# A change to a kernel

A Trainium2 kernel in raw Bass. Each change is traced through the code before it is run; then its result is given, and at the end why.

## The inputs

From the reference program:

~~~python
D_MODEL = 1024
BATCH = 1
SEQ = 512
DEPTH = 1
DEC_BATCH = 8
DEC_SEQ = 1
PAST_LEN = 1024
PAGE_SIZE = 128
HEAD_DIM = 64
POOL_WINDOWS = (2, 4, 8, 16)
POOL_WIDTH = D_MODEL // 4
POOL_GROUP = POOL_WIDTH // len(POOL_WINDOWS)
POOL_STATE = max(POOL_WINDOWS) - 1
NSA_WIDTH = D_MODEL // 2
NSA_HEADS = NSA_WIDTH // HEAD_DIM
NSA_KV_HEADS = 2
NSA_REP = NSA_HEADS // NSA_KV_HEADS
N_BRANCH = 3
CMP_BLOCK = 32
CMP_STRIDE = 16
CMP_HIDDEN = 2 * HEAD_DIM
SEL_BLOCK = 64
SEL_TOPK = 16
CMP_PER_SEL = SEL_BLOCK // CMP_STRIDE
WINDOW = 512
FORCE_BONUS = 1000.0
MEM_LEN = 256
MEM_WIDTH = D_MODEL - POOL_WIDTH - NSA_WIDTH
MEM_HEADS = 4
MEM_HEAD_DIM = MEM_WIDTH // MEM_HEADS
ROPE_DIM = HEAD_DIM // 4
ROPE_THETA = 500000.0
N_EXPERT_GROUPS = 4
EXPERTS_PER_GROUP = 8
TOP_K_INNER = 2
EXPERT_FF = 512
Q_BLOCK = 128
N_KV_SLOTS = 4
NSA_KV_WIDTH = N_BRANCH * 2 * NSA_KV_HEADS * HEAD_DIM
GATE_WIDTH = NSA_HEADS * N_BRANCH
EPS = 1e-6
~~~

The reference program's inputs, by name, type and shape:

~~~text
x_prompt: float32 [1, 512, 1024]
x_sample: float32 [8, 1, 1024]
cache_kv: float32 [1, 80, 128, 4, 2, 64]
cache_win: float32 [1, 8, 512, 2, 2, 64]
state_pool: float32 [1, 8, 15, 256]
cache_mem_kv: float32 [1, 8, 256, 2, 4, 64]
page_table: int32 [8, 8]
mem_prompt: float32 [1, 256, 1024]
g_attn: float32 [1, 1024]
w_in: float32 [1, 1024, 1816]
g_q: float32 [1, 64]
g_k: float32 [1, 3, 64]
pe_cmp: float32 [1, 2, 32, 64]
w_cmp1: float32 [1, 2, 2048, 128]
w_cmp2: float32 [1, 2, 128, 64]
w_pool: float32 [1, 4, 64, 64]
s_pool: float32 [1, 256]
g_mem: float32 [1, 1024]
w_mem_kv: float32 [1, 1024, 512]
g_mq: float32 [1, 64]
g_mk: float32 [1, 64]
g_mix: float32 [1, 1024]
w_out: float32 [1, 1024, 1024]
g_ffn: float32 [1, 1024]
w_router1: float32 [1, 1024, 4]
b_router1: float32 [1, 4]
w_router2: float32 [1, 1024, 4, 8]
b_router2: float32 [1, 4, 8]
w_gate: float32 [1, 4, 8, 1024, 512]
w_up: float32 [1, 4, 8, 1024, 512]
w_down: float32 [1, 4, 8, 512, 1024]
~~~

## The kernel

This version passes the check below. Parts that the changes do not touch are left out, as marked.

~~~python
from contextlib import ExitStack
import concourse.bass as bass
from concourse import mybir
F32 = mybir.dt.float32
BF16 = mybir.dt.bfloat16
I32 = mybir.dt.int32
U32 = mybir.dt.uint32
ALU = mybir.AluOpType
ACT = mybir.ActivationFunctionType
AX = mybir.AxisListType
P = 128
D = 1024
KD = D // P
T = 512
NB = 8
# ... lines 16 to 18 left out
R, G = 4, 2
# ... lines 20 to 27 left out
TILES = T // P
ROWS = [P] * TILES + [NB]
# ... lines 30 to 33 left out
ORDER = [0, 1, NB] + list(range(2, NB))
# ... lines 35 to 37 left out
ZW = 1816
# ... lines 39 to 41 left out
NEXP = 32
FF = 512
KF = FF // P
CAP = 64
NTOK = T + NB
NOVER = (2 * NTOK) // (CAP + 1)
NTILE = NEXP + NOVER
QMAX = (NTOK - 1) // CAP
UNIT = KD * FF
# ... lines 51 to 56 left out
C_SIN = C_COS + 5 * 8
C_UP = C_SIN + 5 * 8
C_ONE = C_UP + P
C_RG = C_ONE + P
# ... lines 61 to 64 left out
C_EI = C_E8 + 8
C_TOK = C_EI + 64
C_CAP = C_TOK + TILES + 1
C_SEL = C_CAP + QMAX
C_HALF = C_SEL + 16 * NB
C_LAST = C_HALF + 1
# ... lines 71 to 77 stand in the diff
BW = C_PDG + 4 * NB
def constants():
    import numpy as np
    c = np.zeros((P, CW), np.float32)
# ... lines 82 to 99 left out
        before = ((tout + P - tin < win) & (tout + P - tin > 0)) / np.float32(win)
# ... lines 101 to 130 left out
    def then(self, ins):
        self.n += 1
        ins.then_inc(self.sem, 1)
        self.eng.wait_ge(self.sem, self.n)
class Kernel:
    def __init__(self, nc, ins, outs):
        self.nc, self.ins, self.outs = nc, ins, outs
# ... lines 138 to 141 left out
    def sem(self, name, stack):
        self.n_sems += 1
        s = self.nc.alloc_semaphore(f"{name}_{self.n_sems}")
# ... lines 145 to 152 left out
    def c(self, at, n, rows=P):
        return self.consts[0:rows, at:at + n]
    def front_parts(self, sizes):
        parts, at = [], 0
        for n in sizes:
            parts.append(self.front[:, at:at + n])
            at += n
        return parts
    def project(self):
# ... lines 162 to 176 left out
        xin = [xin2[:, 0, :], xin2[:, 1, :], self.w_b[:, 6 * ZW:6 * ZW + D]]
        gstat = self.w_b[:, 6 * ZW + D:6 * ZW + D + n_items * NG].rearrange("p (t n) -> p t n", n=NG)
        S = lambda n: self.sem(n, st)
# ... lines 180 to 184 left out
        ms_ready, rms_ready, sq_ready, gms_ready, grms_ready, z_done, stored = (S(n) for n in (
# ... lines 186 to 188 left out
        self.norm_done, self.turned_x, self.z_made, self.z_kept, self.heads_done, self.stored = xn_ready, xT_in_psum, z_in_psum, z_ready, z_done, stored
# ... lines 190 to 197 left out
        done = lambda t: sum(chunks[:t])
# ... lines 199 to 202 left out
        def sync(sp):
            sp.dma_start(xin[0][0:rows[0], :], xs[0]).then_inc(x_in[0], 16)
# ... lines 205 to 207 left out
            sp.dma_start(xin[1][0:rows[1], :], xs[1]).then_inc(x_in[1], 16)
            for j in range(4):
                sp.dma_start(early[:, 2 * j:2 * j + 2, :] if j < 3 else late[:, :, :], I["w_in"].rearrange("(p k) n -> p k n", k=KD)[:, 2 * j:2 * j + 2, :]).then_inc(win_in, 16)
                if j == 0:
                    sp.dma_start(g_head[:, :], I["g_head"].partition_broadcast(P)).then_inc(head_in, 16)
                    sp.dma_start(xin[2][0:rows[2], :], xs[2]).then_inc(x_in[2], 16)
            for t in range(3, n_items):
                sp.wait_ge(xn_ready, t - 2)
                sp.dma_start(xin[t % 3][0:rows[t], :], xs[t]).then_inc(x_in[t % 3], 16)
            for j in range(2):
                sp.wait_ge(z_done, j + 1)
                sp.dma_start(O["mem_p"][j * P:(j + 1) * P, :], memz[:, j, :]).then_inc(stored, 16)
            sp.wait_ge(stored, 32)
# ... lines 221 to 260 left out
        def vector(dve):
# ... lines 262 to 276 left out
            def heads(t):
# ... lines 278 to 290 left out
                last = nc.vector.tensor_tensor(buf, buf, g_head[0:r, V0 - Q0:V0 - Q0 + w] if t < first else g_head[0:r, 0:w], ALU.mult)
# ... lines 292 to 302 left out
                for j, (a, b) in enumerate(((x1, cos), (x2, sin), (x2, cos), (x1, sin))):
                    last = nc.vector.tensor_tensor(rot[:, j, :, :], a, b, ALU.mult)
# ... lines 305 to 403 left out
    def stream(self):
        nc, I, O = self.nc, self.ins, self.outs
        st = ExitStack()
        S = lambda n: self.sem(n, st)
# ... lines 408 to 410 left out
        xk, KsT, KwT, KmT, gxk, _, xv, gxv, _, Q, Qm, w2, w2pad, imp, scb, sst, kTn, gat, g64, hbias, zb, _, winK, memK = self.front_parts(
# ... lines 412 to 436 left out
        ps, z = self.ps, self.z
# ... lines 438 to 445 left out
        place = {s: j for j, s in enumerate(ORDER)}
# ... lines 447 to 707 left out
        def tensor(pe):
# ... lines 709 to 741 left out
            def compress(j, q, taps):
                if taps[0] == 0:
                    last = ORDER[3 * j + 2]
# ... lines 745 to 874 left out
    def project_and_stream(self, st):
# ... lines 876 to 878 left out
        def _(dve):
# ... lines 880 to 882 left out
        def _(sp):
# ... lines 884 to 886 left out
        def _(pool):
# ... lines 888 to 890 left out
        def _(act):
# ... lines 892 to 894 left out
        def _(pe):
            project[4](pe)
            stream[4](pe)
# ... lines 898 to 905 stand in the diff
        self.mkT = mkT.rearrange("p (a n) -> p a n", a=2)
        self.xin4 = xin.rearrange("p (j n) -> p j n", j=2)
        self.rms = rms.rearrange("p (j n) -> p j n", j=2)
        self.state, self.cols = state, cols
        self.w_pool = w_pool.rearrange("p (a d) -> p a d", a=2)
# ... lines 911 to 922 stand in the diff
        sp.dma_start(self.state[0:NB * STATE, :], I["state_pool"]).then_inc(self.mix_consts_in, 16)
        with self.nc.allow_non_contiguous_dma("1280 gains"):
            for a, n, src in ((KD, 2, 2 * D), (0, KD, 0)):
                sp.dma_start(self.cols[:, a:a + n], I["mix_rows"][src:src + n * P].rearrange("(k p) -> p k", p=P)).then_inc(self.cols_in, 16)
        for i in range(2):
            sp.dma_start(self.rows4[i], I["x"][OUT_ORDER[i] * P:OUT_ORDER[i] * P + P, :]).then_inc(self.x4_in[i], 16)
        sp.dma_start(self.rows_g, I["mix_rows"][D:].partition_broadcast(P)).then_inc(self.wout_in, 16)
        for j in range(2):
            sp.dma_start(self.w_out[:, 4 * j:4 * j + 4, :], I["w_out"].rearrange("(k p) n -> p k n", k=KD)[:, 4 * j:4 * j + 4, :]).then_inc(self.wout_in, 16)
        sp.dma_start(self.w_router, I["w_router"].rearrange("(p k) n -> p k n", k=KD)).then_inc(self.wout_in, 16)
    def attend(self):
        nc, I, O = self.nc, self.ins, self.outs
        st = ExitStack()
        S = lambda n: self.sem(n, st)
        ps, z = self.ps, self.z
# ... lines 938 to 940 left out
        mT, mz, mkT, gate, stt, rms, cols, sqT = self.mT, self.mz, self.mkT, self.gate, self.stt, self.rms, self.cols, self.sqT
# ... lines 942 to 946 left out
        bands, state, w_pool = self.bands, self.state, self.w_pool
# ... lines 948 to 955 left out
        (r_in_psum, rT_a, rT_d, y_in_psum, y_out, y_squared, s_in_psum, os_out, rs_out, ys_in_psum, ys_out) = (S(n) for n in (
            "r_in_psum", "rT_a", "rT_d", "y_in_psum", "y_out", "y_squared", "s_in_psum", "os_out", "rs_out", "ys_in_psum", "ys_out"))
# ... lines 958 to 980 left out
        for t in range(TILES):
            base, n, more, k = units.index((t, "cmp", range(R))), R // fit[t], R // fit[t + 1] + 1 if t + 1 < TILES else 0, t + 2
# ... lines 983 to 1004 left out
        def sync(sp):
            sp.dma_start(self.bands, I["bands"]).then_inc(self.bands_in, 16)
            for j in range(2):
                sp.dma_start(mz[:, j, :], O["mem_p"][j * P:(j + 1) * P, :]).then_inc(mz_in, 16)
            self.load_mix(sp)
        def gpsimd(pool):
            def square(a):
                pool.wait_ge(ssq_in_psum, a + 1)
                if a == 0:
                    pool.wait_ge(os_out, 1)
                    pool.wait_ge(ys_out, 1)
                    nc.gpsimd.tensor_tensor(sqT[:, :, 0:NB], mT[:, :, T:NTOK], mT[:, :, T:NTOK], ALU.mult).then_inc(squared, 1)
# ... lines 1017 to 1027 left out
        def tensor(pe):
# ... lines 1029 to 1036 left out
            def score(u):
# ... lines 1038 to 1042 left out
                last = {}
# ... lines 1044 to 1062 left out
                last[0].then_inc(scores, 1)
# ... lines 1064 to 1188 left out
        def vector(dve):
# ... lines 1190 to 1229 left out
            def factor(u):
# ... lines 1231 to 1233 left out
                total, f = stt[:, u % 6, 2, 0:2 * n], stt[:, u % 6, 3, 0:2 * n]
# ... lines 1235 to 1244 left out
                else:
# ... lines 1246 to 1248 left out
                    nc.vector.tensor_tensor(fj, fj, gate[:, t, c:c + 2 * n].rearrange("p (n j) -> p j n", j=2), ALU.mult).then_inc(factors, 1)
# ... lines 1250 to 1253 left out
                else:
                    nc.vector.tensor_tensor(pr, pr, f[:, n:2 * n].unsqueeze(2).broadcast_to([P, n, w]), ALU.mult).then_inc(weighed_d, 1)
# ... lines 1256 to 1265 left out
            def sample_raw():
                dve.wait_ge(s_in_psum, 1)
                nc.vector.tensor_copy(rT[:, :, T:NTOK], ps[:, 7, half:half + 2 * NB].rearrange("p (a n) -> p a n", a=2)).then_inc(rs_out, 1)
                nc.vector.tensor_copy(mT[:, 2:KD, T:NTOK], ps[:, 7, half + 32:half + 32 + 6 * NB].rearrange("p (k n) -> p k n", k=6)).then_inc(os_out, 1)
# ... lines 1270 to 1323 left out
        def scalar(act):
            act.wait_ge(gclamp, 1)
            nc.scalar.activation(gate[:, :, :], gate[:, :, :], ACT.Exp, scale=-1.0).then_inc(gexp, 1)
# ... lines 1327 to 1359 left out
            def out(t):
                act.wait_ge(valued, end_of[t] + 1)
                nc.scalar.copy(mT[:, 2:6, t * P:t * P + P], ps[:, 6, :].rearrange("p (k n) -> p k n", k=4))
                nc.scalar.copy(mT[:, 6:8, t * P:t * P + P], ps[:, 7, 0:256].rearrange("p (k n) -> p k n", k=2)).then_inc(o_out, 1)
# ... lines 1364 to 1372 left out
            for a in range(2):
                act.wait_ge(y_in_psum, a + 1)
                nc.scalar.activation(mT[:, a, 0:T], ps[:, 6 + a, :], ACT.Copy, scale=cols[:, KD + a:KD + a + 1]).then_inc(y_out, 1)
                nc.scalar.activation(sqT[:, 4 * a:4 * a + 4, :].rearrange("p k n -> p (k n)"), ps[:, 6 + a, :], ACT.Square, scale=cols[:, KD + a:KD + a + 1]).then_inc(y_squared, 1)
# ... lines 1377 to 1399 left out
    def mix(self):
        nc, I, O = self.nc, self.ins, self.outs
        st = ExitStack()
        S = lambda n: self.sem(n, st)
        ps = self.ps
        NT = TILES + 1
        mT, w_out, w_router, rows_g = self.mT, self.w_out, self.w_router, self.rows_g
        wout_in, x_in = self.wout_in, self.x4_in
        valued, p_turned, o_out, normed, NV = self.attend_sems
        h = xin = self.rows4
        hn = self.area[:, 0:2 * D].rearrange("p (j n) -> p j n", j=2)
# ... lines 1411 to 1440 stand in the diff
                t = OUT_ORDER[i]
                sp.dma_start(xin[i][0:ROWS[t], :], I["x"][t * P:t * P + ROWS[t], :]).then_inc(x_in[i], 16)
            between = [(6, 7), (0, 1), (2,), (), ()]
            for i, t in enumerate(OUT_ORDER):
                r = ROWS[t]
# ... lines 1446 to 1453 left out
                sp.dma_start(self.hn_dram[t * P:t * P + r, :], hn[0:r, i % 2, :]).then_inc(stored[i % 2], 16)
                sp.dma_start(O["y"][t * P:t * P + r, :], h[i][0:r, :]).then_inc(stored[i % 2], 16)
            for u in (4, 9):
                self.load_unit(sp, u)
            sp.wait_ge(stored[0], 32 * ((NT + 1) // 2))
            sp.wait_ge(stored[1], 32 * (NT // 2))
            sp.wait_ge(l_in_psum, NT)
            self.load_unit(sp, 8)
            sp.wait_ge(l_out, NT)
# ... lines 1463 to 1470 stand in the diff
            pool.wait_ge(stored[1], 32 * (NT // 2))
            pool.wait_ge(l_in_psum, NT)
            for p in range(2):
                self.gather(pool, p)
        def tensor(pe, last_ssq):
            ident = lambda n: self.consts[0:n, C_ID:C_ID + n]
            def out_proj(i):
                t = OUT_ORDER[i]
                r, b = ROWS[t], 2 * (i % 2)
# ... lines 1480 to 1482 left out
                if i >= 2:
                    pe.wait_ge(h_read, i - 1)
# ... lines 1485 to 1504 left out
            def router(i):
                r = ROWS[OUT_ORDER[i]]
                pe.wait_ge(hT_ready, i + 1)
                if i >= 2:
                    pe.wait_ge(l_out, i - 1)
# ... lines 1510 to 1512 left out
            def stay_awake(n):
                for _ in range(n):
                    nc.tensor.matmul(ps[:, 3, :], self.c(C_ONE, P), self.consts[:, 0:512], start=True, stop=True)
# ... lines 1516 to 1524 left out
            stay_awake(3)
            turn_hn(NT - 1)
            stay_awake(1)
# ... lines 1528 to 1551 stand in the diff
                act.wait_ge(hT_in_psum, i + 1)
                if i >= 2:
                    act.wait_ge(l_in_psum, i - 1)
                nc.scalar.copy(hT[:, i % 2, :, 0:r], ps[:, 4:6, :].rearrange("p a (k t) -> p (a k) t", t=P)[:, :, 0:r]).then_inc(hT_ready, 1)
            for i, t in enumerate(OUT_ORDER):
                r = ROWS[t]
                if t == TILES:
# ... lines 1559 to 1561 left out
                    ins.then_inc(h_copied, 1)
                act.wait_ge(hms, i + 1)
                nc.scalar.activation(sq[0:r, 1:2], sq[0:r, 0:1], ACT.Sqrt).then_inc(hroot, 1)
                if i >= 1:
                    route(i - 1)
            route(NT - 1)
            act.wait_ge(lclear, 1)
# ... lines 1569 to 1575 stand in the diff
                ranks = wide(self.c(order, n).unsqueeze(1))
                ch.then(nc.vector.tensor_reduce(tmp[:, :, 0:1], src, AX.X, ALU.max))
                ch.then(nc.vector.tensor_tensor(dst, src, wide(tmp[:, :, 0:1]), ALU.is_equal))
                ch.then(nc.vector.tensor_tensor(dst, dst, ranks, ALU.mult))
                ch.then(nc.vector.tensor_reduce(tmp[:, :, 1:2], dst, AX.X, ALU.max))
                ch.then(nc.vector.tensor_tensor(dst, ranks, wide(tmp[:, :, 1:2]), ALU.is_equal))
            def norm_h(i):
                t = OUT_ORDER[i]
                r, b = ROWS[t], 2 * (i % 2)
                dve.wait_ge(h_in_psum, hcount[i])
                dve.wait_ge(x_in[i], 16)
                if i >= 2:
                    dve.wait_ge(stored[i % 2], 32 * (i // 2))
                if t < TILES:
                    nc.vector.tensor_tensor(h[i][0:r, :].rearrange("p (a n) -> p a n", a=2), ps[0:r, b:b + 2, :],
                                            xin[i][0:r, :].rearrange("p (a n) -> p a n", a=2), ALU.add).then_inc(h_read, 1)
                else:
                    dve.wait_ge(h_copied, 1)
                    nc.vector.tensor_tensor(h[i][0:r, :], spread[0:r, :], xin[i][0:r, :], ALU.add).then_inc(h_read, 1)
                dve.wait_ge(h_read, i + 1)
                ch.then(nc.vector.tensor_tensor_reduce(hn[0:r, i % 2, :], h[i][0:r, :], h[i][0:r, :], 1.0, 0.0, ALU.mult, ALU.add, sq[0:r, 2:3]))
                nc.vector.tensor_scalar(sq[0:r, 0:1], sq[0:r, 2:3], 1.0 / D, EPS, ALU.mult, ALU.add).then_inc(hms, 1)
                dve.wait_ge(hroot, i + 1)
                ch.then(nc.vector.reciprocal(sq[0:r, 3:4], sq[0:r, 1:2]))
                nc.vector.scalar_tensor_tensor(hn[0:r, i % 2, :], h[i][0:r, :], sq[0:r, 3:4], gf[0:r, :], ALU.mult, ALU.mult).then_inc(hn_ready, 1)
            def logits(i):
                t = OUT_ORDER[i]
                dve.wait_ge(l_in_psum, i + 1)
                nc.vector.tensor_tensor(lg[0:ROWS[t], t, :], ps[0:ROWS[t], 6 + i % 2, 0:36], br[0:ROWS[t], :], ALU.add).then_inc(l_out, 1)
# ... lines 1605 to 1611 left out
            dve.wait_ge(l_out, NT)
            f = lambda a, n: ro[:, :, a:a + n]
            L = lg[:, :, :]
            low = prod[:, :, 0, :].rearrange("p t (g e) -> p t g e", g=4)
            first_top(f(8, 4), L[:, :, 0:4], C_G4, 4, f(48, 2))
            ch.then(nc.vector.tensor_tensor(f(0, 4), L[:, :, 0:4], f(48, 1).broadcast_to([P, NT, 4]), ALU.subtract))
            ch.then(nc.vector.tensor_tensor(low, L[:, :, 4:36].rearrange("p t (g e) -> p t g e", g=4),
                                            f(8, 4).unsqueeze(3).broadcast_to([P, NT, 4, 8]), ALU.mult))
            ch.then(nc.vector.tensor_reduce(f(16, 8), low.rearrange("p t g e -> p t e g"), AX.X, ALU.add))
            first_top(f(24, 8), f(16, 8), C_E8, 8, f(50, 2))
            ch.then(nc.vector.scalar_tensor_tensor(f(40, 8), f(24, 8), NEG, f(16, 8), ALU.mult, ALU.add))
            first_top(f(32, 8), f(40, 8), C_E8, 8, f(52, 2))
            nc.vector.tensor_tensor(f(4, 1), f(52, 1), f(50, 1), ALU.subtract).then_inc(lclear, 1)
            for k in range(2):
                ins = nc.vector.tensor_tensor(one[:, :, k, :].rearrange("p t (g e) -> p t g e", g=4), f(8, 4).unsqueeze(3).broadcast_to([P, NT, 4, 8]),
# ... lines 1627 to 1703 stand in the diff
        st_a, attend = self.attend()
        st_m, mix = self.mix()
        with self.nc.Block("attend_and_mix") as block:
            @block.sync
            def _(sp):
# ... lines 1709 to 1711 left out
            def _(pool):
# ... lines 1713 to 1715 left out
            def _(dve):
                mix[2](dve, attend[2](dve))
            @block.scalar
            def _(act):
# ... lines 1720 to 1722 left out
            def _(pe):
# ... lines 1724 to 1740 left out
    def gather(self, pool, p):
        pool.indirect_dma_start(out=self.xg[:, p % 2, :], out_offset=None, in_=self.hn_dram,
                                in_offset=bass.IndirectOffsetOnAxis(ap=self.pairs[:, p:p + 1].bitcast(U32), axis=0),
                                bounds_check=NTOK - 1, oob_is_err=False).then_inc(self.xg_in[p % 2], 16)
    def experts(self):
        nc, I, O = self.nc, self.ins, self.outs
        st = ExitStack()
        S = lambda n: self.sem(n, st)
        ps, xg, xg_in, unit_in = self.ps, self.xg, self.xg_in, self.unit_in
        FH = FF // 2
        _, _, xT, gc, hh, hT, yb = self.front_parts((UNIT, UNIT, 4 * KD * CAP, 2 * FH, 2 * FH, KF * CAP, D))
# ... lines 1752 to 1754 left out
        (x_turned, xT_ready, gate_done, up_done, ge_ready, hh_ready, h_turned, hT_ready, y_in_psum, y_copied, y_out, steps) = (
            S(n) for n in ("x_turned", "xTe_ready", "gate_done", "up_done", "ge_ready", "hh_ready",
                           "h_turned", "hTe_ready", "ye_in_psum", "y_copied", "y_out", "experts_dve"))
        rows = O["y"].rearrange("n (a d) -> (n a) d", a=2)
        NU = 3 * NEXP
# ... lines 1760 to 1765 stand in the diff
        def scatter(pool, n, slot, sem):
            pool.indirect_dma_start(out=rows, out_offset=bass.IndirectOffsetOnAxis(ap=self.halves[:, n:n + 1].bitcast(U32), axis=0),
                                    in_=yb[:, slot, :], in_offset=None, bounds_check=2 * NTOK - 1, oob_is_err=False,
                                    compute_op=ALU.add).then_inc(sem, 16)
        block = st.enter_context(nc.Block("experts"))
        @block.sync
        def _(sp):
            for u in range(RING, NU):
                if u >= RING:
# ... lines 1775 to 1779 left out
                    else:
                        sp.wait_ge(y_in_psum, 2 * n + 2)
                self.load_unit(sp, u)
            with needed(sp):
                sp.wait_ge(y_in_psum, 2 * NEXP)
# ... lines 1785 to 1793 left out
        def _(pool):
# ... lines 1795 to 1803 left out
                scatter(pool, n, n % 2, y_out)
            pool.wait_ge(self.moved, 32)
            pool.wait_ge(y_out, 16 * NEXP)
# ... lines 1807 to 1812 stand in the diff
                    pool.indirect_dma_start(out=xg[0:CAP, 0, :], out_offset=None, in_=self.hn_dram,
                                            in_offset=bass.IndirectOffsetOnAxis(ap=self.over_rows[:, j:j + 1].bitcast(U32), axis=0),
                                            bounds_check=NTOK - 1, oob_is_err=False).then_inc(o_xg_in, 16)
# ... lines 1816 to 1820 left out
        def _(pe):
# ... lines 1822 to 1833 left out
            def gate_up(n):
                pe.wait_ge(xT_ready, n // 2 * 2 + 2)
                slot = n % 2
                for m, bank, done in ((0, slot, gate_done), (1, 2 + slot, up_done)):
                    w = self.gate_or_up(3 * n + m)
                    for k in range(KD):
                        if k % 4 == 0:
                            arrived(3 * n + m, k // 4)
                        for h in range(2):
                            ins = nc.tensor.matmul(ps[h * CAP:h * CAP + CAP, bank, 0:FH], xT[:, n // 2 % 2, k, CAP * slot:CAP * slot + CAP], w[:, k, h * FH:h * FH + FH],
                                                   start=(k == 0), stop=(k == KD - 1))
                            if k == KD - 1:
                                ins.then_inc(done, 1)
# ... lines 1847 to 1854 left out
            def down(n):
# ... lines 1856 to 1859 left out
                for k in range(KF):
# ... lines 1861 to 1863 left out
                    for a in range(2):
                        ins = nc.tensor.matmul(ps[a * CAP:a * CAP + CAP, 6 + n % 2, :], hT[:, j, h * CAP:h * CAP + CAP], wd[:, h, j, 512 * a:512 * a + 512],
                                               start=(k == 0), stop=(k == KF - 1))
                        if k == KF - 1:
                            ins.then_inc(y_in_psum, 1)
# ... lines 1869 to 1877 left out
                if n >= 1:
                    down(n - 1)
                turn_h(n)
# ... lines 1881 to 1886 stand in the diff
                    pe.wait_ge(o_xT, j + 1)
                    pe.wait_ge(o_w_in, j * 48 + 48)
                    for u in range(2):
                        for k in range(KD):
                            for h in range(2):
                                ins = nc.tensor.matmul(ps[h * CAP:h * CAP + CAP, 2 * u, 0:FH], o_x[:, k, :], self.gate_or_up(u)[:, k, h * FH:h * FH + FH],
# ... lines 1893 to 1904 left out
        def _(dve):
# ... lines 1906 to 1909 left out
            def act_fn(n):
                slot = n % 2
                g, u = ps[0:2 * CAP, slot, 0:FH], ps[0:2 * CAP, 2 + slot, 0:FH]
                dve.wait_ge(ge_ready, n + 1)
                ch.then(nc.vector.scalar_tensor_tensor(gc[:, slot, :], gc[:, slot, :], 1.0, g, ALU.add, ALU.mult))
                dve.wait_ge(up_done, n * 2 + 2)
                nc.vector.tensor_tensor(hh[:, slot, :], gc[:, slot, :], u, ALU.mult).then_inc(hh_ready, 1)
            def take_h(n):
                dve.wait_ge(h_turned, n + 1)
                nc.vector.tensor_copy(hT[:, :, :].rearrange("p k s -> p (k s)"), ps[:, 5, 0:KF * CAP]).then_inc(hT_ready, 1)
            take_x(0, 0)
            take_x(0, 1)
            for n in range(NEXP):
                act_fn(n)
                if n + 2 < NEXP:
# ... lines 1925 to 1930 stand in the diff
                    nc.vector.tensor_copy(o_x.rearrange("p k s -> p (k s)"), ps[:, 4, 0:KD * CAP]).then_inc(o_xT, 1)
                    dve.wait_ge(o_gate_up, j + 1)
                    dve.wait_ge(o_ge, j + 1)
# ... lines 1934 to 1937 left out
                    nc.vector.tensor_copy(hT[:, :, :].rearrange("p k s -> p (k s)"), ps[:, 5, 0:KF * CAP]).then_inc(o_hT, 1)
        @block.scalar
        def _(act):
            def tanh(n):
# ... lines 1942 to 1944 left out
                nc.scalar.activation(gc[:, n % 2, :], ps[0:2 * CAP, n % 2, 0:FH], ACT.Tanh, scale=0.5).then_inc(ge_ready, 1)
            def take_y(n):
                act.wait_ge(y_in_psum, n * 2 + 2)
                if n >= 2:
                    act.wait_ge(y_out, 16 * (n - 1))
                nc.scalar.activation(yb[:, n % 2, :], ps[0:2 * CAP, 6 + n % 2, :], ACT.Copy, scale=self.slot_w[:, n:n + 1]).then_inc(y_copied, 1)
# ... lines 1951 to 1955 left out
            with needed(act):
                act.wait_ge(y_out, 16 * NEXP)
                with act.Fori(0, NOVER) as j:
# ... lines 1959 to 1961 left out
                    nc.scalar.activation(yb[:, 0, :], ps[:, 6, :], ACT.Copy, scale=self.slot_w[:, bass.ds(j + NEXP, 1)]).then_inc(o_y_ready, 1)
        self.close(st)
    def run(self):
        nc = self.nc
        sb = self.sb
        with self.stack:
# ... lines 1968 to 1971 left out
            self.w_b = sb("w_b", [P, 3 * KD * FF])
# ... lines 1973 to 1975 left out
            self.unit_in = [[self.sem(f"unit_in{j}_{h}", self.stack) for j in range(RING)] for h in range(2)]
            self.xg_in = [self.sem(f"xg_in{j}", self.stack) for j in range(2)]
            self.pages_in, self.w1_in = self.sem("pages_in", self.stack), self.sem("w1_in", self.stack)
            self.ps = self.stack.enter_context(nc.psum_tensor("ps", [P, 8, 512], F32))
# ... lines 1980 to 1985 left out
            self.over_rows = sb("over_rows", [CAP, NOVER], I32)
            self.halves = sb("halves", [P, NTILE], I32)
            self.slot_w = sb("slot_w", [P, NTILE])
            self.xg = sb("xg", [P, 2, D])
            self.over_e = sb("over_e", [1, NOVER], I32)
            self.n_over = sb("n_over", [1, 1], I32)
            self.z = sb("z", [P, TILES + 1, ZW])
            flat = self.z[:, :, :].rearrange("p t c -> p (t c)")
# ... lines 1994 to 1996 left out
            self.kcv = sb("kcv", [P, NSEQ * 192])
            self.kcT = self.kcv[:, 0:NSEQ * 64].rearrange("p (s n) -> p s n", s=NSEQ)
            self.vc = self.kcv[0:64, NSEQ * 64:].rearrange("p (s n) -> p s n", s=NSEQ)
            self.front = sb("front", [P, FRONT])
# ... lines 2001 to 2047 left out
    ins = {k: nc.dram_tensor(f"in_{k}", v.shape, mybir.dt.from_np(v.dtype), kind="ExternalInput").ap() for k, v in arrays.items()}
# ... lines 2049 to 2057 left out
~~~

## The check

Each version is built for the chip and then run in the instruction-level simulator with its race detector on. The run must end, and the outputs must be finite and agree with the reference within bounds. A version can fail by a data race, a semaphore race, a deadlock, NaN or inf, wrong values, a read of memory that it has not written, or a refusal by the build. The simulator fills memory that was never written with NaN and refuses most reads of bytes that still belong to an earlier tile.

## Change 1, to the kernel above

~~~diff
--- before.py
+++ after.py
@@ -71,7 +71,8 @@
 CW = C_LAST + 1
 FAR = 2048
 OUT_ORDER = [0, 1, TILES, 2, 3]
-ROUTE = [(TILES + 1) * n for n in (36, 72, 2 * NEXP, NEXP)] + [(TILES + 2) * NEXP, (TILES + 1) * 2 * NEXP]
+ROUTE = [(TILES + 1) * n for n in (36, 72, NEXP, 2 * NEXP, 2 * NEXP, 2 * NEXP, 2 * CAP)]
+KEEP = [2 * (TILES + 1) * NEXP, NEXP, 2 * (TILES + 1), 2 * (TILES + 1), NEXP]
 C_BAND = 0
 C_PST = C_BAND + 12 * P
 C_PDG = C_PST + 4 * NB
@@ -898,8 +899,8 @@
         self.close(st)
     def alloc_mix(self):
         w, ROW = self.w_b, D + 256 + 36
-        (area, mT, mz, mkT, xin, rms, state, w_pool, cols, w_router, gate, stt, sq, place, pw, tok, scan, _) = self.front_parts(
-            (4 * D, KD * NTOK, 1024, 512, 2 * D, 256, 256, 128, 10, KD * 36, TILES * 24, 6 * 32, 8, 60, 10, 10, 96, 258))
+        (area, mT, mz, mkT, xin, rms, state, w_pool, cols, w_router, gate, stt, sq, _) = self.front_parts(
+            (4 * D, KD * NTOK, 1024, 512, 2 * D, 256, 256, 128, 10, KD * 36, TILES * 24, 6 * 32, 8, 434))
         self.area, self.late_room = area, mT
         self.mT = mT.rearrange("p (k n) -> p k n", k=KD)
         self.mz = mz.rearrange("p (j n) -> p j n", j=2)
@@ -911,12 +912,16 @@
         self.w_router = w_router.rearrange("p (k n) -> p k n", k=KD)
         self.gate = gate.rearrange("p (t n) -> p t n", t=TILES)
         self.stt = stt.rearrange("p (u j n) -> p u j n", u=6, j=4)
-        self.small_mix = (sq, place, pw, tok, scan)
+        self.sq = sq
         self.w_out, self.rows_g, self.bands = w[:, 0:8192].rearrange("p (k n) -> p k n", k=KD), w[:, 8192:8192 + ROW], w[:, 8192 + ROW:8192 + ROW + BW]
         self.sqT = w[:, 8192 + ROW + BW:8192 + ROW + BW + D].rearrange("p (k n) -> p k n", k=KD)
         self.bands_in, self.mix_consts_in, self.cols_in, self.wout_in = (self.sem(n, self.stack) for n in ("bands_in", "mix_consts_in", "cols_in", "wout_in"))
         self.x4_in = [self.sem(f"x4_in{j}", self.stack) for j in range(TILES + 1)]
         self.rows4 = [self.xin4[:, 0, :], self.xin4[:, 1, :], self.xg[:, 0, :], self.xg[:, 1, :], self.kcv[:, 0:D]]
+    def kept(self):
+        keep, NT = self.kcv[:, D:], TILES + 1
+        one, total, rank, pw, row = (keep[:, sum(KEEP[:j]):sum(KEEP[:j + 1])] for j in range(5))
+        return one.rearrange("p (t k e) -> p t k e", t=NT, k=2), total, rank, pw.rearrange("p (t k) -> p t k", t=NT), row
     def load_mix(self, sp):
         I = self.ins
         sp.dma_start(self.w_pool, I["w_pool"].rearrange("(a p) d -> p a d", a=2)).then_inc(self.mix_consts_in, 16)
@@ -1411,30 +1416,22 @@
         hT = self.area[:, 2 * D:4 * D].rearrange("p (j k t) -> p j k t", j=2, k=KD)
         spread = self.sqT.rearrange("p k n -> p (k n)")
         room, at = self.front[:, 4 * D + KD * NTOK:], 0
-        lg, ro, one, both, cnt, prod = (room[:, sum(ROUTE[:j]):sum(ROUTE[:j + 1])] for j in range(6))
+        lg, ro, both, prod, hot_tok, hot_w, slot_hot = (room[:, sum(ROUTE[:j]):sum(ROUTE[:j + 1])] for j in range(7))
         lg = lg.rearrange("p (t n) -> p t n", t=NT)
         ro = ro.rearrange("p (t n) -> p t n", t=NT)
-        one = one.rearrange("p (t k e) -> p t k e", t=NT, k=2)
         both = both.rearrange("p (t e) -> p t e", t=NT)
-        cnt = cnt.rearrange("p (t e) -> p t e", t=NT + 1)
-        prod = prod.rearrange("p (t k e) -> p t k e", t=NT, k=2)
-        sq, place, pw, tok, scan = self.small_mix
-        place = place.rearrange("p (j n) -> p j n", j=6)
-        pw = pw.rearrange("p (t k) -> p t k", t=NT)
-        scan = scan.rearrange("p (j e) -> p j e", j=3)
+        prod, hot_tok, hot_w = (a.rearrange("p (t k e) -> p t k e", t=NT, k=2) for a in (prod, hot_tok, hot_w))
+        slot_hot = slot_hot.rearrange("p (n s) -> p n s", s=CAP)
+        one, total, rank, pw, row = self.kept()
+        sq = self.sq
         hcount = [sum(1 if t < TILES else 4 for t in OUT_ORDER[:i + 1]) for i in range(NT)]
         stored = [S(f"h_stored{j}") for j in range(2)]
         names = ("mix_dve", "cleared", "h_in_psum", "hms", "hroot", "hn_ready", "hT_in_psum", "hT_ready", "l_in_psum",
-                 "l_out", "lclear", "lexp", "pair_ready", "cnt_in_psum", "h_read", "h_copied", "hot_ready", "table_in_psum", "table_ready")
+                 "l_out", "lclear", "lexp", "pair_ready", "cnt_in_psum", "tot_in_psum", "h_read", "h_copied", "hot_ready", "hot_w_ready", "table_in_psum", "w_table_in_psum", "table_ready")
         (steps, cleared, h_in_psum, hms, hroot, hn_ready, hT_in_psum, hT_ready, l_in_psum,
-         l_out, lclear, lexp, pair_ready, cnt_in_psum, h_read, h_copied, hot_ready, table_in_psum, table_ready) = (S(n) for n in names)
+         l_out, lclear, lexp, pair_ready, cnt_in_psum, tot_in_psum, h_read, h_copied, hot_ready, hot_w_ready, table_in_psum, w_table_in_psum, table_ready) = (S(n) for n in names)
         gf, br = rows_g[:, 0:D], rows_g[:, D + 256:]
-        wide = self.front[:, 4 * D + KD * NTOK + 1536:]
-        tile_hot = wide[:, 0:4 * NT * NTILE].rearrange("p (n m s) -> p n m s", m=2, s=NTILE)
-        slot_hot = wide[:, 4 * NT * NTILE:4 * NT * NTILE + 2 * NT * CAP].rearrange("p (n s) -> p n s", s=CAP)
-        last = wide[0:1, 4 * NT * NTILE + 2 * NT * CAP:][:, 0:NOVER * NEXP].rearrange("p (j e) -> p j e", e=NEXP)
-        counts = self.rms.rearrange("p j n -> p (j n)")
-        row = self.stt.rearrange("p u j n -> p (u j n)")[:, 0:NTILE]
+        many = self.rms.rearrange("p j n -> p (j n)")[0:1, 0:NEXP * QMAX]
         def sync(sp):
             sp.wait_ge(valued, NV)
             for i in range(2, NT):
@@ -1463,8 +1460,6 @@
             self.load_unit(sp, 5)
         def gpsimd(pool):
             pool.wait_ge(valued, NV)
-            nc.gpsimd.memset(one[:, :, :, :], 0.0).then_inc(cleared, 1)
-            nc.gpsimd.memset(cnt[:, :, :], 0.0).then_inc(cleared, 1)
             nc.gpsimd.memset(lg[:, :, :], 0.0).then_inc(cleared, 1)
             pool.wait_ge(table_ready, 1)
             pool.wait_ge(stored[0], 32 * ((NT + 1) // 2))
@@ -1528,24 +1523,28 @@
             router(NT - 1)
             stay_awake(6)
             pe.wait_ge(pair_ready, 1)
-            for t in range(NT + 1):
-                r = ROWS[t] if t < NT else P
-                out = ps[0:r, 7, NEXP * t:NEXP * t + NEXP]
-                for s in range(min(t, NT)):
-                    ins = nc.tensor.matmul(out, self.c(C_ONE, r, ROWS[s]), both[0:ROWS[s], s, :], start=(s == 0), stop=(t == NT and s == NT - 1))
-                if t < NT:
-                    ins = nc.tensor.matmul(out, self.c(C_UP, r, r), both[0:r, t, :], start=(t == 0), stop=True)
+            flat = lambda n: both[:, 0:n, :].rearrange("p t e -> p (t e)")
+            nc.tensor.matmul(ps[:, 7, 0:TILES * NEXP], self.c(C_UP, P), flat(TILES), start=True, stop=False, skip_group_check=True)
+            nc.tensor.matmul(ps[:, 7, TILES * NEXP:NT * NEXP], self.c(C_UP, P, NB), both[0:NB, TILES, :], start=True, stop=False, skip_group_check=True)
+            for j in range(1, NT):
+                ins = nc.tensor.matmul(ps[:, 7, j * NEXP:NT * NEXP], self.c(C_ONE, P), flat(NT - j), start=False, stop=(j == NT - 1), skip_group_check=True)
             ins.then_inc(cnt_in_psum, 1)
-            stay_awake(10)
+            for t in range(NT):
+                ins = nc.tensor.matmul(ps[:, 6, 64:64 + NEXP], self.c(C_ONE, P, ROWS[t]), both[0:ROWS[t], t, :], start=(t == 0), stop=(t == NT - 1))
+            ins.then_inc(tot_in_psum, 1)
+            stay_awake(1)
             pe.wait_ge(hot_ready, 1)
-            for t in range(NT):
-                for k in range(2):
-                    r, n = ROWS[t], 2 * t + k
-                    for a in range(2):
-                        ins = nc.tensor.matmul(ps[CAP * a:CAP * a + CAP, 0, 0:2 * NTILE], slot_hot[0:r, n, :], tile_hot[0:r, n, :, :].rearrange("p m s -> p (m s)"),
-                                               start=(n == 0), stop=(n == 2 * NT - 1))
-            ins.then_inc(table_in_psum, 1)
-            stay_awake(10)
+            for hot, bank, done in ((hot_tok, 0, table_in_psum), (hot_w, 1, w_table_in_psum)):
+                if bank == 1:
+                    pe.wait_ge(hot_w_ready, 1)
+                for t in range(NT):
+                    for k in range(2):
+                        r, n = ROWS[t], 2 * t + k
+                        for a in range(2):
+                            ins = nc.tensor.matmul(ps[CAP * a:CAP * a + CAP, bank, 0:NEXP], slot_hot[0:r, n, :], hot[0:r, t, k, :],
+                                                   start=(n == 0), stop=(n == 2 * NT - 1))
+                ins.then_inc(done, 1)
+            stay_awake(4)
         def scalar(act):
             def route(i):
                 r = ROWS[OUT_ORDER[i]]
@@ -1569,7 +1568,7 @@
             nc.scalar.activation(ro[:, :, 0:5], ro[:, :, 0:5], ACT.Exp).then_inc(lexp, 1)
         def vector(dve, late_scales):
             ch = Chain(dve, steps)
-            dve.wait_ge(cleared, 3)
+            dve.wait_ge(cleared, 1)
             dve.wait_ge(wout_in, 64)
             def first_top(dst, src, order, n, tmp):
                 wide = lambda a: a.broadcast_to([P, NT, n])
@@ -1627,77 +1626,36 @@
                                               f(24 + 8 * k, 8).unsqueeze(2).broadcast_to([P, NT, 4, 8]), ALU.mult)
             ch.then(ins)
             nc.vector.tensor_tensor(both[:, :, :], one[:, :, 0, :], one[:, :, 1, :], ALU.add).then_inc(pair_ready, 1)
-            for k in range(2):
-                nc.vector.tensor_copy(tok[:, k:2 * NT:2], self.c(C_TOK, NT))
+            each = lambda a: a.broadcast_to([P, NT, 2, NEXP])
+            one3, prod3 = (a.rearrange("p t k e -> p (t k) e") for a in (one, prod))
+            nc.vector.scalar_tensor_tensor(hot_tok, each(self.c(C_TOK, NT).unsqueeze(2).unsqueeze(3)), -float(FAR), one, ALU.add, ALU.mult)
+            dve.wait_ge(cnt_in_psum, 1)
+            ch.then(nc.vector.tensor_tensor(prod, one, each(ps[:, 7, 0:NT * NEXP].rearrange("p (t e) -> p t e", t=NT).unsqueeze(2)), ALU.mult))
+            ch.then(nc.vector.tensor_reduce(rank, prod3, AX.X, ALU.add))
+            nc.vector.tensor_tensor(slot_hot, rank.unsqueeze(2).broadcast_to([P, 2 * NT, CAP]),
+                                    self.c(C_EI, CAP).unsqueeze(1).broadcast_to([P, 2 * NT, CAP]), ALU.is_equal).then_inc(hot_ready, 1)
             dve.wait_ge(lexp, 1)
             ch.then(nc.vector.tensor_reduce(f(54, 1), f(0, 4), AX.X, ALU.add))
             ch.then(nc.vector.tensor_scalar(f(55, 1), f(4, 1), 1.0, None, ALU.add))
             ch.then(nc.vector.tensor_tensor(f(54, 1), f(54, 1), f(55, 1), ALU.mult))
             ch.then(nc.vector.reciprocal(pw[:, :, 0:1], f(54, 1)))
-            nc.vector.tensor_tensor(pw[:, :, 1:2], pw[:, :, 0:1], f(4, 1), ALU.mult)
-            v = lambda j: place[:, j, :]
-            one3 = one[:, :, :, :].rearrange("p t k e -> p (t k) e")
-            prod3 = prod[:, :, :, :].rearrange("p t k e -> p (t k) e")
-            RANK, EXP, BASE, QQ, SLOT, TILE = range(6)
-            experts = self.c(C_EI, NEXP)
-            ch.then(nc.vector.tensor_tensor(prod3, one3, experts.unsqueeze(1).broadcast_to([P, 2 * NT, NEXP]), ALU.mult))
-            ch.then(nc.vector.tensor_reduce(v(EXP), prod3, AX.X, ALU.add))
-            dve.wait_ge(cnt_in_psum, 1)
-            nc.vector.tensor_copy(cnt[:, 0:TILES, :], ps[:, 7, 0:TILES * NEXP].rearrange("p (t e) -> p t e", t=TILES))
-            nc.vector.tensor_copy(cnt[0:NB, TILES, :], ps[0:NB, 7, TILES * NEXP:NT * NEXP])
-            ch.then(nc.vector.tensor_copy(cnt[:, NT, :], ps[:, 7, NT * NEXP:(NT + 1) * NEXP]))
-            over, a, b = scan[:, 0, :], scan[:, 1, :], scan[:, 2, :]
-            steps_of = self.c(C_CAP, QMAX)
-            many = counts[:, 0:NEXP * QMAX].rearrange("p (e q) -> p e q", q=QMAX)
-            ch.then(nc.vector.tensor_tensor(many, cnt[:, NT, :].unsqueeze(2).broadcast_to([P, NEXP, QMAX]),
-                                            steps_of.unsqueeze(1).broadcast_to([P, NEXP, QMAX]), ALU.is_gt))
-            ch.then(nc.vector.tensor_reduce(over, many, AX.X, ALU.add))
-            ch.then(nc.vector.tensor_copy(a, over))
-            d = 1
-            while d < NEXP:
-                nc.vector.tensor_copy(b[:, 0:d], a[:, 0:d])
-                ch.then(nc.vector.tensor_tensor(b[:, d:NEXP], a[:, d:NEXP], a[:, 0:NEXP - d], ALU.add))
-                a, b = b, a
-                d *= 2
-            ch.then(nc.vector.tensor_tensor(b, a, over, ALU.subtract))
-            ch.then(nc.vector.tensor_tensor(b, b, experts, ALU.subtract))
-            for k in range(2):
-                ins = nc.vector.tensor_tensor(prod[:, :, k, :], one[:, :, k, :], cnt[:, 0:NT, :], ALU.mult)
-            ch.then(ins)
-            ch.then(nc.vector.tensor_reduce(v(RANK), prod3, AX.X, ALU.add))
-            ch.then(nc.vector.tensor_tensor(prod3, one3, b.unsqueeze(1).broadcast_to([P, 2 * NT, NEXP]), ALU.mult))
-            ch.then(nc.vector.tensor_reduce(v(BASE), prod3, AX.X, ALU.add))
-            many = counts[:, 0:2 * NT * QMAX].rearrange("p (n q) -> p n q", q=QMAX)
-            ch.then(nc.vector.tensor_tensor(many, v(RANK).unsqueeze(2).broadcast_to([P, 2 * NT, QMAX]),
-                                            steps_of.unsqueeze(1).broadcast_to([P, 2 * NT, QMAX]), ALU.is_ge))
-            ch.then(nc.vector.tensor_reduce(v(QQ), many, AX.X, ALU.add))
-            ch.then(nc.vector.scalar_tensor_tensor(v(SLOT), v(QQ), -float(CAP), v(RANK), ALU.mult, ALU.add))
-            ch.then(nc.vector.scalar_tensor_tensor(v(TILE), v(QQ), float(NEXP - 1), v(BASE), ALU.add, ALU.add))
-            ch.then(nc.vector.scalar_tensor_tensor(v(TILE), v(QQ), 1.0, v(TILE), ALU.min, ALU.mult))
-            ch.then(nc.vector.tensor_tensor(v(TILE), v(TILE), v(EXP), ALU.add))
-            dve.wait_ge(stored[0], 32 * ((NT + 1) // 2))
-            dve.wait_ge(stored[1], 32 * (NT // 2))
-            nc.vector.tensor_tensor(slot_hot, v(SLOT).unsqueeze(2).broadcast_to([P, 2 * NT, CAP]),
-                                    self.c(C_EI, CAP).unsqueeze(1).broadcast_to([P, 2 * NT, CAP]), ALU.is_equal)
-            hot, weighted = tile_hot[:, :, 0, :], tile_hot[:, :, 1, :]
-            ch.then(nc.vector.tensor_tensor(hot, v(TILE).unsqueeze(2).broadcast_to([P, 2 * NT, NTILE]),
-                                            self.c(C_EI, NTILE).unsqueeze(1).broadcast_to([P, 2 * NT, NTILE]), ALU.is_equal))
-            ch.then(nc.vector.tensor_tensor(weighted, hot, pw[:, :, :].rearrange("p t k -> p (t k)").unsqueeze(2).broadcast_to([P, 2 * NT, NTILE]), ALU.mult))
-            nc.vector.scalar_tensor_tensor(hot, tok[:, :].unsqueeze(2).broadcast_to([P, 2 * NT, NTILE]), -float(FAR), hot, ALU.add, ALU.mult).then_inc(hot_ready, 1)
-            nc.vector.tensor_copy(self.n_over[:, :], a[0:1, NEXP - 1:NEXP])
-            ch.then(nc.vector.tensor_tensor(last, a[0:1, :].unsqueeze(1).broadcast_to([1, NOVER, NEXP]),
-                                            self.c(C_EI, NOVER, 1).unsqueeze(2).broadcast_to([1, NOVER, NEXP]), ALU.is_le))
-            ch.then(nc.vector.tensor_reduce(prod[0:1, 0, 0, 0:NOVER], last, AX.X, ALU.add))
-            ch.then(nc.vector.tensor_scalar(self.over_e[:, :], prod[0:1, 0, 0, 0:NOVER], float(NEXP - 1), None, ALU.min))
+            ch.then(nc.vector.tensor_tensor(pw[:, :, 1:2], pw[:, :, 0:1], f(4, 1), ALU.mult))
+            nc.vector.tensor_tensor(hot_w, one, each(pw.unsqueeze(3)), ALU.mult).then_inc(hot_w_ready, 1)
             dve.wait_ge(table_in_psum, 1)
-            ch.then(nc.vector.tensor_scalar(row, ps[:, 0, 0:NTILE], float(FAR), self.c(C_LAST, 1), ALU.add, ALU.min))
+            ch.then(nc.vector.tensor_scalar(row, ps[:, 0, 0:NEXP], float(FAR), self.c(C_LAST, 1), ALU.add, ALU.min))
             for a in range(2):
                 half = slice(CAP * a, CAP * a + CAP)
                 ins = nc.vector.tensor_copy(self.pairs[half, :], row[half, a:NEXP:2])
             ins.then_inc(table_ready, 1)
-            nc.vector.tensor_copy(self.over_rows[:, :], row[0:CAP, NEXP:NTILE])
-            nc.vector.tensor_scalar(self.halves[:, :], row, 2.0, self.c(C_HALF, 1), ALU.mult, ALU.add)
-            nc.vector.tensor_scalar(self.slot_w[:, :], ps[:, 0, NTILE:2 * NTILE], 0.5, None, ALU.mult)
+            nc.vector.tensor_scalar(self.halves[:, 0:NEXP], row, 2.0, self.c(C_HALF, 1), ALU.mult, ALU.add)
+            dve.wait_ge(tot_in_psum, 1)
+            ch.then(nc.vector.tensor_copy(total, ps[:, 6, 64:64 + NEXP]))
+            ch.then(nc.vector.tensor_tensor(many.rearrange("p (e q) -> p e q", q=QMAX), total[0:1, :].unsqueeze(2).broadcast_to([1, NEXP, QMAX]),
+                                            self.c(C_CAP, QMAX, 1).unsqueeze(1).broadcast_to([1, NEXP, QMAX]), ALU.is_gt))
+            ch.then(nc.vector.tensor_reduce(sq[0:1, 4:5], many, AX.X, ALU.add))
+            nc.vector.tensor_copy(self.n_over[:, :], sq[0:1, 4:5])
+            dve.wait_ge(w_table_in_psum, 1)
+            nc.vector.tensor_scalar(self.slot_w[:, 0:NEXP], ps[:, 1, 0:NEXP], 0.5, None, ALU.mult)
         return st, (sync, gpsimd, vector, scalar, tensor)
     def attend_and_mix(self):
         self.alloc_mix()
@@ -1760,6 +1718,12 @@
         (tile_free, o_w_in, o_xg_in, o_x_turned, o_xT, o_gate_up, o_ge, o_a1, o_hh, o_h_turned, o_hT, o_y_psum, o_y_ready, o_y_out) = (
             S(n) for n in ("tile_free", "o_w_in", "o_xg_in", "o_x_turned", "o_xT", "o_gate_up", "o_ge", "o_a1",
                            "o_hh", "o_h_turned", "o_hT", "o_y_psum", "o_y_ready", "o_y_out"))
+        o_hot_ready, o_table_in_psum, o_tables_ready = (S(n) for n in ("o_hot_ready", "o_table_in_psum", "o_tables_ready"))
+        NT = TILES + 1
+        o_sizes = [2 * NT * NEXP, 2 * NT * CAP, 4 * NT * NOVER, NEXP * QMAX, 3 * NEXP, 60, NOVER, NOVER * NEXP]
+        o_prod, o_slot_hot, o_tile_hot, o_many, o_scan, o_place, o_row, o_last = (self.w_b[:, sum(o_sizes[:j]):sum(o_sizes[:j + 1])] for j in range(8))
+        o_slot_hot = o_slot_hot.rearrange("p (n s) -> p n s", s=CAP)
+        o_tile_hot = o_tile_hot.rearrange("p (n m s) -> p n m s", m=2, s=NOVER)
         o_x = xT[:, 0, 0:4, :].rearrange("p k s -> p (k s)").rearrange("p (k s) -> p k s", s=CAP)
         def needed(eng):
             return eng.If(eng.value_load(self.n_over[0:1, 0:1], min_val=0, max_val=NOVER) > 0)
@@ -1807,6 +1771,7 @@
             with needed(pool):
                 pool.wait_ge(x_turned, NEXP)
                 pool.wait_ge(y_copied, NEXP)
+                pool.wait_ge(o_tables_ready, 1)
                 pool.sem_inc(tile_free, 1)
                 for j in range(NOVER):
                     n = NEXP + j
@@ -1881,6 +1846,13 @@
             down(NEXP - 1)
             with needed(pe):
                 pe.wait_ge(y_copied, NEXP)
+                pe.wait_ge(o_hot_ready, 1)
+                for n in range(2 * NT):
+                    r = ROWS[n // 2]
+                    for a in range(2):
+                        ins = nc.tensor.matmul(ps[CAP * a:CAP * a + CAP, 0, 0:2 * NOVER], o_slot_hot[0:r, n, :], o_tile_hot[0:r, n, :, :].rearrange("p m s -> p (m s)"),
+                                               start=(n == 0), stop=(n == 2 * NT - 1))
+                ins.then_inc(o_table_in_psum, 1)
                 with pe.Fori(0, NOVER) as j:
                     pe.wait_ge(o_xg_in, j * 16 + 16)
                     turn(4, xg[0:CAP, 0, :], KD).then_inc(o_x_turned, 1)
@@ -1925,6 +1897,53 @@
                     take_x(n // 2 + 1, n % 2)
                 take_h(n)
             with needed(dve):
+                dve.wait_ge(y_in_psum, 2 * NEXP)
+                one, total, rank, pw, _ = self.kept()
+                one3, prod3 = one.rearrange("p t k e -> p (t k) e"), o_prod.rearrange("p (n e) -> p n e", e=NEXP)
+                place = o_place.rearrange("p (j n) -> p j n", j=6)
+                base, full, tile, slot = (place[:, j, :] for j in range(4))
+                experts, steps_of = self.c(C_EI, NEXP), self.c(C_CAP, QMAX)
+                over, a, b = (o_scan[:, NEXP * j:NEXP * j + NEXP] for j in range(3))
+                many = o_many.rearrange("p (e q) -> p e q", q=QMAX)
+                ch.then(nc.vector.tensor_tensor(many, total.unsqueeze(2).broadcast_to([P, NEXP, QMAX]),
+                                                steps_of.unsqueeze(1).broadcast_to([P, NEXP, QMAX]), ALU.is_gt))
+                ch.then(nc.vector.tensor_reduce(over, many, AX.X, ALU.add))
+                ch.then(nc.vector.tensor_copy(a, over))
+                d = 1
+                while d < NEXP:
+                    nc.vector.tensor_copy(b[:, 0:d], a[:, 0:d])
+                    ch.then(nc.vector.tensor_tensor(b[:, d:NEXP], a[:, d:NEXP], a[:, 0:NEXP - d], ALU.add))
+                    a, b = b, a
+                    d *= 2
+                last = o_last[0:1, :].rearrange("p (j e) -> p j e", e=NEXP)
+                ch.then(nc.vector.tensor_tensor(last, a[0:1, :].unsqueeze(1).broadcast_to([1, NOVER, NEXP]),
+                                                self.c(C_EI, NOVER, 1).unsqueeze(2).broadcast_to([1, NOVER, NEXP]), ALU.is_le))
+                ch.then(nc.vector.tensor_reduce(o_row[0:1, :], last, AX.X, ALU.add))
+                ch.then(nc.vector.tensor_scalar(self.over_e[:, :], o_row[0:1, :], float(NEXP - 1), None, ALU.min))
+                ch.then(nc.vector.tensor_tensor(b, a, over, ALU.subtract))
+                ch.then(nc.vector.tensor_tensor(prod3, one3, b.unsqueeze(1).broadcast_to([P, 2 * NT, NEXP]), ALU.mult))
+                ch.then(nc.vector.tensor_reduce(base, prod3, AX.X, ALU.add))
+                many = o_many[:, 0:2 * NT * QMAX].rearrange("p (n q) -> p n q", q=QMAX)
+                ch.then(nc.vector.tensor_tensor(many, rank.unsqueeze(2).broadcast_to([P, 2 * NT, QMAX]),
+                                                steps_of.unsqueeze(1).broadcast_to([P, 2 * NT, QMAX]), ALU.is_ge))
+                ch.then(nc.vector.tensor_reduce(full, many, AX.X, ALU.add))
+                ch.then(nc.vector.scalar_tensor_tensor(slot, full, -float(CAP), rank, ALU.mult, ALU.add))
+                ch.then(nc.vector.tensor_tensor(tile, full, base, ALU.add))
+                ch.then(nc.vector.scalar_tensor_tensor(tile, full, 1.0, tile, ALU.min, ALU.mult))
+                ch.then(nc.vector.tensor_tensor(o_slot_hot, slot.unsqueeze(2).broadcast_to([P, 2 * NT, CAP]),
+                                                self.c(C_EI, CAP).unsqueeze(1).broadcast_to([P, 2 * NT, CAP]), ALU.is_equal))
+                hot, weighted = o_tile_hot[:, :, 0, :], o_tile_hot[:, :, 1, :]
+                ch.then(nc.vector.tensor_tensor(hot, tile.unsqueeze(2).broadcast_to([P, 2 * NT, NOVER]),
+                                                self.c(C_EI + 1, NOVER).unsqueeze(1).broadcast_to([P, 2 * NT, NOVER]), ALU.is_equal))
+                ch.then(nc.vector.tensor_tensor(weighted, hot, pw.rearrange("p t k -> p (t k)").unsqueeze(2).broadcast_to([P, 2 * NT, NOVER]), ALU.mult))
+                for k in range(2):
+                    ins = nc.vector.scalar_tensor_tensor(hot[:, k:2 * NT:2, :], self.c(C_TOK, NT).unsqueeze(2).broadcast_to([P, NT, NOVER]), -float(FAR), hot[:, k:2 * NT:2, :], ALU.add, ALU.mult)
+                ins.then_inc(o_hot_ready, 1)
+                dve.wait_ge(o_table_in_psum, 1)
+                ch.then(nc.vector.tensor_scalar(o_row, ps[:, 0, 0:NOVER], float(FAR), self.c(C_LAST, 1), ALU.add, ALU.min))
+                nc.vector.tensor_copy(self.over_rows[:, :], o_row[0:CAP, :])
+                nc.vector.tensor_scalar(self.halves[:, NEXP:NTILE], o_row, 2.0, self.c(C_HALF, 1), ALU.mult, ALU.add)
+                nc.vector.tensor_scalar(self.slot_w[:, NEXP:NTILE], ps[:, 0, NOVER:2 * NOVER], 0.5, None, ALU.mult).then_inc(o_tables_ready, 1)
                 with dve.Fori(0, NOVER) as j:
                     g, u, v = ps[:, 0, 0:FH], ps[:, 2, 0:FH], gc[:, 0, :]
                     dve.wait_ge(o_x_turned, j + 1)
~~~

### Trace

1. Hunks, in order.
   - `ROUTE` becomes seven sizes; with TILES+1 = 5 they are 180, 360, 160, 320, 320, 320, 640. `KEEP` is 320, 32, 10, 10, 32.
   - `alloc_mix` drops `place, pw, tok, scan`; `kept()` puts `one, total, rank, pw, row` in `kcv[:, D:]`.
   - `mix` setup: new views, `many` in `rms`, and new semaphores `tot_in_psum`, `hot_w_ready`, `w_table_in_psum`.
   - gpsimd loses two memsets; the vector wait on `cleared` goes from 3 to 1.
   - tensor: ranks in bank 7 by batched matmuls, totals in bank 6 columns 64 to 95, tables in banks 0 and 1.
   - vector: a shorter rank and table path; the waits on `stored` are removed.
   - experts: overflow tables are built under `needed`, in `w_b` and bank 0, with `o_hot_ready`, `o_table_in_psum`, `o_tables_ready`.

2. Space in `front`. Room starts at 4096 + 4160 = 8256, which is `mz`. `mz` and `mkT` take 1536 columns, then `xin` takes 2048. Offsets in room: lg 0–180, ro –540, both –700, prod –1020, hot_tok –1340, hot_w –1660, slot_hot –2300. So `hot_w` and `slot_hot` cover columns 0 to 763 of `xin4[:, 0, :]`, which is `h[0]`.

3. Does the removed wait on `stored` leave a race with the DMA of `h[0]` to `O["y"]`? That DMA is issued for i=0 on `stored[0]`. `norm_h(2)` runs `dve.wait_ge(stored[i % 2], 32 * (i // 2))`, which is `stored[0] >= 32`. The two i=0 stores give exactly 32, and the i=2 stores cannot start before `norm_h(2)` has made its rows. `h[0]` has therefore been read before any hot table is written. `h[1]` begins at 2560, above 2300, and is untouched. No race here.

4. Space in `kcv`. `ORDER` names nine sequences, so the width is 9 * 192 = 1728, and 704 columns remain above D. `KEEP` sums to 404. The earlier contents (`vc`) are read by attention; the vector engine waits for `cleared`, which gpsimd raises after `valued, NV`. `rows4[4]` ends at column 1024, so it does not overlap.

5. Are the dropped memsets needed? `one` is written over all of [P, NT] for k = 0 and 1, from `ro`, which comes from `lg`, still cleared. `cnt` no longer exists. The only remaining `cleared` increment is one, and the wait is 1.

6. The rank matmuls, bank 7. They are, in issue order:
   - A: `nc.tensor.matmul(ps[:, 7, 0:TILES * NEXP], self.c(C_UP, P), flat(TILES), start=True, ...)`, columns 0–127, partitions 0–127.
   - B: `nc.tensor.matmul(ps[:, 7, TILES * NEXP:NT * NEXP], self.c(C_UP, P, NB), both[0:NB, TILES, :], start=True, ...)`, columns 128–159. Its stationary operand has 128 columns, so it also writes partitions 0–127.
   - j=1: columns 32–159, `flat(4)`, `start=False`.
   - j=2: columns 64–159, `flat(3)`; j=3: columns 96–159; j=4: columns 128–159, stop.
   Shapes match: 4*32 = 128, 3*32 = 96, 64, 32.

7. Does B's `start=True` disturb A's open sum? By the Trainium skill's PSUM page, a matmul with the first flag clears the written bits of the whole 2 KiB bank on every quadrant it writes, not just its own columns; a later matmul without the flag overwrites where the bit is clear. After A, bits 0–127 are set. After B, only bits 128–159 are set, in all four quadrants. At j=1, columns 32–127 have clear bits, so the earlier-tile counts replace A's in-tile prefixes. Columns 128–159 add correctly. j=2 and j=3 then add onto values that lack the prefix.

8. Values after the group: tile 0 holds its right prefix (columns 0–31 are never rewritten). Tile 4 is right. Tiles 1, 2 and 3 hold only the totals of earlier tiles. `skip_group_check=True` silences the group check and changes no bit. The removed loop finished each column block before the next began, so a clear could not harm a sum still growing.

9. Follow it. In tile 1 every token of one expert gets the same `rank`, so `slot_hot` puts them in one slot. With 128 tokens and two of 32 experts each, about eight pairs per expert share a slot. `hot_tok` carries tok - 2048; the table entry is their sum plus 2048. For tokens 130 and 140 that is 130 + 140 - 2048 = -1778. The minimum with `C_LAST` leaves it negative, `bitcast(U32)` makes it far out of bounds, and `oob_is_err=False` skips it. The expert contributions of both tokens are lost. `xg` holds older finite rows, so no NaN is forced. Scatter skips the same rows. Many rows of `y` lack their expert sums.

10. Remaining handshakes.
   - Totals: `ps[:, 6, 64:96]` come after `pair_ready`, which follows the `l_out` waits, so the logits in bank 6 have been read; the vector reads after `tot_in_psum`.
   - Bank 0 is read while PE writes bank 1; banks differ, and each read has its own wait.
   - `hot_w_ready` follows chained `pw`.
   - `many` needs 32 * 8 = 256, and `rms` has 256; `sq` column 4 is within 8.
   - `tensor_tensor` for `prod` has three free dims and one PSUM input, which is legal.

11. Overflow branch. `o_sizes` sum to 320+640+320+256+96+60+16+512 = 2220 of 12288 in `w_b`. The vector waits `y_in_psum >= 64`, so all down products are finished. PE waits `o_hot_ready`; the vector waits `o_table_in_psum`; pool waits `o_tables_ready` before `tile_free`. No cycle appears: PE's own wait on `y_copied` is met by ScalarE. Where the first overflow weight load lands and waits is left out.

12. Weighing. The riskiest moved write, the tables over `h[0]`, is closed by `norm_h(2)`'s wait. The certain fault is the second `start=True` in bank 7, on every schedule because PE issues in order. No wait or space fault was found that would come before it. The forecast is finite outputs that miss expert contributions for most tokens of tiles 1 to 3, provided the written bits are followed at bank granularity.

Verdict before the run: it gives wrong values (chance of passing: 12 in 100).

### Result

The version was refused by the build.

~~~text
AssertionError: scalar_tensor_tensor: in0 lowers to [[1153, 128], [1, 5], [0, 2], [0, 32]], which has 3 free dimensions of more than one element; the compiler back end takes at most two besides the partition dimension (contiguous dimensions merge: slice or rearrange the operand so that they do, or issue one scalar_tensor_tensor per outer index) (the compiler back end: "ScalarTensorTensor instruction requires 2D or 3D inputs")
  line 2022, in run: self.attend_and_mix()
  line 1673, in attend_and_mix: @block.vector
  line 1675, in _: mix[2](dve, attend[2](dve))
  line 1631, in vector: nc.vector.scalar_tensor_tensor(hot_tok, each(self.c(C_TOK, NT).unsqueeze(2).unsqueeze(3)), -float(FAR), one, ALU.add, ALU.mult)
~~~

## Trying a fix

The message rejects in0 of the first hot table's `scalar_tensor_tensor`. The row pitch of `consts` is 1153; the free dimensions are five tiles at step 1, two choices at step 0 and 32 experts at step 0. They stay three, and two is the limit. Change 1 set this off by stretching `C_TOK` through `each` to [P, NT, 2, NEXP]. One instruction per choice k is needed, leaving 5 by 32 in each operand, as the overflow branch already does. The other printed uses of this operation have at most two free dimensions; the remaining `each` calls are `tensor_tensor`. Behind it, steps 7 and 8 hold: the second `start=True` in bank 7 clears the open sum's bits. One starting product over all 160 columns removes that clear.

~~~diff
--- before.py
+++ after.py
@@ -1525,6 +1525,5 @@
             pe.wait_ge(pair_ready, 1)
             flat = lambda n: both[:, 0:n, :].rearrange("p t e -> p (t e)")
-            nc.tensor.matmul(ps[:, 7, 0:TILES * NEXP], self.c(C_UP, P), flat(TILES), start=True, stop=False, skip_group_check=True)
-            nc.tensor.matmul(ps[:, 7, TILES * NEXP:NT * NEXP], self.c(C_UP, P, NB), both[0:NB, TILES, :], start=True, stop=False, skip_group_check=True)
+            nc.tensor.matmul(ps[:, 7, 0:NT * NEXP], self.c(C_UP, P), flat(NT), start=True, stop=False, skip_group_check=True)
             for j in range(1, NT):
                 ins = nc.tensor.matmul(ps[:, 7, j * NEXP:NT * NEXP], self.c(C_ONE, P), flat(NT - j), start=False, stop=(j == NT - 1), skip_group_check=True)
@@ -1629,5 +1628,6 @@
             each = lambda a: a.broadcast_to([P, NT, 2, NEXP])
             one3, prod3 = (a.rearrange("p t k e -> p (t k) e") for a in (one, prod))
-            nc.vector.scalar_tensor_tensor(hot_tok, each(self.c(C_TOK, NT).unsqueeze(2).unsqueeze(3)), -float(FAR), one, ALU.add, ALU.mult)
+            for k in range(2):
+                nc.vector.scalar_tensor_tensor(hot_tok[:, :, k, :], self.c(C_TOK, NT).unsqueeze(2).broadcast_to([P, NT, NEXP]), -float(FAR), one[:, :, k, :], ALU.add, ALU.mult)
             dve.wait_ge(cnt_in_psum, 1)
             ch.then(nc.vector.tensor_tensor(prod, one, each(ps[:, 7, 0:NT * NEXP].rearrange("p (t e) -> p t e", t=NT).unsqueeze(2)), ALU.mult))
~~~

Both operations on `hot_tok` now have two free dimensions, and nothing clears bank 7 between the prefix and its later additions. The merged product also reads rows 8 to 127 of the last tile. They are finite because `lg` is cleared, and an upper-triangular `C_UP` keeps them out of ranks 0 to 7; later rows are never used. Left-out overflow waits and space reused in `w_b` remain the main risk, but no other printed fault was found. Chance of passing: 76 in 100.

The patched version passed the check.

The run confirms that the two edits together pass the check; the patched version was not run on a chip. The patch cures the refusal without added waits, at the price of one more vector instruction. The bank 7 hunk was not tested alone. "later rows are never used" is false: the `prod` product reads them, but the table matmuls stop at `slot_hot[0:r, n, :]`. An "upper-triangular `C_UP`" rests on a left-out line. "One instruction per choice k is needed" is too strict: the earlier `tok`, which held each token number twice, let one instruction do it with two free dimensions.

## Why change 1 failed

The deciding rule comes from the message, which states it for `scalar_tensor_tensor`. It does not hold for `tensor_tensor`: the one into `prod` passes in the patched version with its three-dimensional broadcast. Before the change, `tok` held each token number twice, so its broadcast had two free dimensions. For bank 7 the rule is the Trainium skill's on PSUM: a first-flag matmul clears the whole bank's written bits in every quadrant it writes. The removed loop was safe because it finished each column block first.

On a chip. The build refuses this version, so no program exists and nothing reaches a chip.

The trace in hindsight. Step 10 was incomplete. It rightly called the three free dimensions of the `tensor_tensor` for `prod` legal, but no step counted those of the `scalar_tensor_tensor` two lines earlier, which uses the same `each` broadcast. Step 9 used `hot_tok` for its values only. The printed code gave a hint: the overflow twin in the same change is split with `for k in range(2)`, so that each operand has two free dimensions. Step 12's forecast of finite outputs and the verdict of wrong values did not come about, since the build refused the version first. Step 12's narrower statement, that no wait or space fault comes before the bank clear, is not contradicted, since the refusal is neither.

Steps 6 and 7 agree with the skill's rule. The wrong values of steps 8 and 9 were never run, so no result confirms them. Step 9's "about eight pairs" is right: 128 * 2 / 32.

To carry over. When a change adds or reshapes an operand of `scalar_tensor_tensor`, count its free dimensions of more than one element after merging contiguous ones, for this instruction separately from `tensor_tensor`, before tracing values; more than two is refused.
